# A change to a kernel

A Trainium2 kernel in raw Bass. Each change is traced through the code before it is run; then its result is given, and at the end why.

## The inputs

From the reference program:

~~~python
D_MODEL = 1024
BATCH = 1
SEQ = 256
DEPTH = 2
NSA_HEADS = 8
NSA_KV_GROUPS = 2
NSA_HPG = NSA_HEADS // NSA_KV_GROUPS
NSA_HEAD_DIM = 64
NSA_WIDTH = NSA_HEADS * NSA_HEAD_DIM
NSA_KV_WIDTH = NSA_KV_GROUPS * NSA_HEAD_DIM
NSA_N_KV = 6
CMP_BLOCK = 32
CMP_STRIDE = 16
SEL_BLOCK = 64
SEL_TOP_N = 16
WINDOW = 512
NSA_QBLOCK = 64
POOL_WINDOWS = (2, 4, 8, 16)
POOL_GROUPS = len(POOL_WINDOWS)
POOL_WIDTH = D_MODEL - NSA_WIDTH
POOL_GROUP_DIM = POOL_WIDTH // POOL_GROUPS
A_IN = NSA_WIDTH + NSA_N_KV * NSA_KV_WIDTH + 3 * NSA_HEADS + POOL_WIDTH
GLA_HEADS = 4
GLA_KEY_WIDTH = D_MODEL // 2
GLA_VAL_WIDTH = D_MODEL
GLA_DK = GLA_KEY_WIDTH // GLA_HEADS
GLA_DV = GLA_VAL_WIDTH // GLA_HEADS
GLA_GATE_RANK = 16
GLA_TAU = 16.0
GLA_CHUNK = 64
C_IN = 2 * GLA_KEY_WIDTH + 2 * GLA_VAL_WIDTH + GLA_GATE_RANK
D_FF = 4 * D_MODEL
N_EVEN = (DEPTH + 1) // 2
N_ODD = DEPTH // 2
ALPHA = (2 * DEPTH) ** 0.25
BETA = (8 * DEPTH) ** -0.25
LN_EPS = 1e-5
MASK_VALUE = -1e30
DEPTH_2 = 1
def setup_inputs(seed=0):
    out = dict(first_inputs(seed))
    for name, value in second_inputs(seed + 1).items():
        if name != "x":
            out[name + "_2"] = value
    return out
def setup_inputs(seed=0):
    import zlib
    import numpy as np
    out = dict(_drawn_inputs(seed))
    spreads = {}
    factors = {'a_cmp_pos': 8.0,
     'a_cmp_b1': 21.903,
     'c_gate_b': 5.487,
     'dn_norm_g_2': 2.846,
     'sgu_ln_g_2': 6.026,
     'sgu_ln_b_2': 37.303,
     'spatial_b_2': 2.9,
     'router_group_b_2': 6.204,
     'router_expert_b_2': 32.968,
     'ln2_b_2': 2.858}
    for name, (base, spread) in spreads.items():
        noise = np.random.default_rng([zlib.crc32(name.encode()), seed]).standard_normal(out[name].shape)
        drawn = base * np.exp(spread * noise) if base else spread * noise
        out[name] = __import__('jax').numpy.asarray(drawn.astype(out[name].dtype))
    for name, factor in factors.items():
        out[name] = (out[name] * factor).astype(out[name].dtype)
    return out
~~~

## The kernel

This version passes the check below. Parts that the changes do not touch are left out, as marked.

~~~python
from contextlib import ExitStack
import concourse.bass as bass
from concourse import mybir
ALU = mybir.AluOpType
ACT = mybir.ActivationFunctionType
AX = mybir.AxisListType
F32 = mybir.dt.float32
BF16 = mybir.dt.bfloat16
F32R = mybir.dt.float32r
P = 128
T = 256
TT = T // P
D = 1024
KT = D // P
BANK = 512
# ... lines 16 to 18 left out
PARTS = 3
# ... lines 20 to 26 left out
NFF = 16
# ... lines 28 to 30 left out
FIRST_SMALL = 16 * 3
LEVELS = 7
def build(nc, A, out):
    def bc(ap, shape):
        return ap.broadcast_to(shape)
    with ExitStack() as ctx:
        def sb(name, shape, dt=F32):
            return ctx.enter_context(nc.sbuf_tensor(name, shape, dt))
        sems = {}
        def S(name):
            if name not in sems:
                sems[name] = ctx.enter_context(nc.semaphore(name))
            return sems[name]
        PS = ctx.enter_context(nc.psum_tensor("PS", [P, 8, BANK], F32))
        ring = sb("ring", [P, RING, PIECE])
# ... lines 46 to 53 stand in the diff
        gb = sb("gb", [P, 2, D])
        ident = sb("ident", [P, P])
        identb = sb("identb", [P, P], BF16)
        maskb = sb("maskb", [P, P], BF16)
        ones = sb("ones", [P, P])
        tri = sb("tri", [P, P])
        tril = sb("tril", [P, P])
        trif = sb("trif", [P, P])
        blk = sb("blk", [P, P])
        lvl = sb("lvl", [P, LEVELS, P], BF16)
        lvl0 = sb("lvl0", [P, P])
        cmk = sb("cmk", [P, TT, 16])
        cma = sb("cma", [P, TT, 16])
        hmask = sb("hmask", [P, 4])
        vec = sb("vec", [P, P])
        cw = sb("cw", [P, P])
        w2c = sb("w2c", [CH, 2, 64])
# ... lines 71 to 73 left out
        n_hi = sb("n_hi", [P, 608], F32R)
        n_lo = sb("n_lo", [P, 608], F32R)
        def narrow_view(t, name):
            o, n = NARROW[name]
            return t[:, o:o + KT * n].rearrange("p (k n) -> p k n", n=n)
        pick = sb("pick", [P, NEXP], F32R)
        c_pair = sb("c_pair", [P, TT, 2, NEXP], F32R)
        c_rows = sb("c_rows", [P, T], F32R)
        brt = sb("brt", [P, 20])
        adt = sb("adt", [P, 2, 8])
        st = sb("st", [P, 96])
        AR = sb("AR", [P, 15500])
        cst = sb("cst", [P, 4])
# ... lines 87 to 133 left out
        n_v = carve(13400, KT, T)
        f_h = carve(0, 4, BANK)
# ... lines 136 to 168 left out
        s_vn = sb("s_vn", [P, 4, P])
        s_abT, e_lgT = carve(11276, T), carve(7984, T)
        s_ab = sb("s_ab", [P, TT, 16])
        s_sc = sb("s_sc", [P, 8, TT, 8])
# ... lines 173 to 179 left out
        def cols(pre, src, c0, n, first=0):
            for i in range(n):
                c = c0 + W * i
                chunks.append(((pre, first + i), [((0, P), src[:, c:c + W].rearrange("(k p) n -> p k n", p=P), (KT, W))]))
        def paired(pre, src, c0, n, first=0):
            for i in range(n):
                c, r = c0 + 2 * W * (i // 2), D // 2 * (i % 2)
                chunks.append(((pre, first + i), [((0, P), src[r:r + D // 2, c:c + 2 * W].rearrange("(k p) n -> p k n", p=P), (KT // 2, 2 * W))]))
# ... lines 188 to 197 left out
        for name, c in (("ak", 768), ("av", 768 + P)):
            chunks.append((name, [(a, aw[:, c + W * a:c + W * a + P].rearrange("(k p) n -> p k n", p=P), (KT, P)) for a in range(2)]))
# ... lines 200 to 204 left out
        def mlp_stream(l):
            w1, w2 = A["mlp_w1"][l], A["mlp_w2"][l]
            for c in range(NFF):
                cols(f"f{l}w1", w1, W * c, 1, c)
                if 0 < c < NFF - 1:
                    rowsof(f"f{l}w2", w2, W * (c - 1), 1, c - 1)
            rowsof(f"f{l}w2", w2, W * (NFF - 2), 2, NFF - 2)
# ... lines 212 to 254 left out
        def colview(t, n):
            return t[:, n, :].rearrange("p (k n) -> p k n", k=KT)
# ... lines 257 to 266 left out
        def claim(pe, name, bank):
            n = used[bank]
            used[bank] += 1
            use[name] = bank, n
            if n:
                pe.wait_ge(S(f"evac{bank}"), n)
            return PS[:, bank, :]
        def close(ins, name, chunk=None):
            bank, n = use[name]
            ins.then_inc(S(f"full{bank}"), 1)
            pieces_for[name] = reached[0]
            filled_by[name] = len(filled)
            if chunk is not None:
                release[chunk] = f"full{bank}", n + 1
        def full(eng, name):
            bank, n = use[name]
            eng.wait_ge(S(f"full{bank}"), n + 1)
            return PS[:, bank, :]
        def evacuated(ins, name):
            ins.then_inc(S(f"evac{use[name][0]}"), 1)
        def read_out(eng, name):
            bank, n = use[name]
            eng.wait_ge(S(f"evac{bank}"), n + 1)
        turn = [0]
        def nxt(lo=0, hi=8):
            turn[0] += 1
            return lo + turn[0] % (hi - lo)
        block = ctx.enter_context(nc.Block())
        @block.tensor
        def _(pe):
# ... lines 297 to 309 left out
            def take_high(chunk):
                m = part[chunk]
                reached[0] = m + 1
                pe.wait_ge(S("hi_split"), m + 1)
                return m % PARTS
            def take_low(chunk):
                pe.wait_ge(S("pieces_split"), part[chunk] + 1)
            def high_products(out, w, x, token, first):
                for i in range(2):
                    a, b = (x[i], w) if token else (w, x[i])
                    mm(out, a, b, start=first and i == 0, stop=False, skip_group_check=True)
            def low_product(out, w, x, token, last):
                a, b = (x[0], w) if token else (w, x[0])
                return mm(out, a, b, start=False, stop=last, skip_group_check=True)
            def products(out, a_hi, a_lo, b_hi, b_lo, first, last):
                mm(out, a_hi, b_hi, start=first, stop=False, skip_group_check=True)
                mm(out, a_hi, b_lo, start=False, stop=False, skip_group_check=True)
                return mm(out, a_lo, b_hi, start=False, stop=last, skip_group_check=True)
            def by_feature(chunk, a_hi=x_hi, a_lo=x_lo, lo=0, hi=8, ready=None):
                n = take_high(chunk)
                wh, wl = colview(w_hi, n), colview(w_lo, n)
                ps = claim(pe, chunk, nxt(lo, hi))
                for m in range(2):
                    for k in range(KT):
                        if m == 0 and k % 2 == 0 and ready is not None:
                            read_out(pe, ready[k // 2])
                        c, o = slice(m * P, (m + 1) * P), slice(m * T, (m + 1) * T)
                        high_products(ps[:, o], wh[:, k, c], (a_hi[:, k, :], a_lo[:, k, :]), False, (m, k) == (0, 0))
                take_low(chunk)
                for m in range(2):
                    for k in range(KT):
# ... lines 341 to 346 stand in the diff
                ps = claim(pe, chunk, nxt(lo, 8))
                for half in range(2):
                    ks = range(KT // 2 * half, KT // 2 * (half + 1))
                    pe.wait_ge(S("hi_split" if half else "first_hi"), 1)
                    for x_ in (x_hi, x_lo):
                        for m in range(2):
                            for k in ks:
                                if m == 0 and k % 2 == 0:
                                    if x_ is x_hi:
                                        pe.wait_ge(S("x0_hi"), k // 2 + 1)
                                    else:
                                        read_out(pe, ready[k // 2])
                                c, o = slice(m * P, (m + 1) * P), slice(m * T, (m + 1) * T)
                                mm(ps[:, o], wh[:, k, c], x_[:, k, :], start=x_ is x_hi and (m, k) == (0, 0), stop=False, skip_group_check=True)
                    pe.wait_ge(S("pieces_split" if half else "first_lo"), 1)
                    for m in range(2):
                        for k in ks:
                            c, o = slice(m * P, (m + 1) * P), slice(m * T, (m + 1) * T)
                            ins = low_product(ps[:, o], wl[:, k, c], (x_hi[:, k, :],), False, k == KT - 1)
                close(ins, chunk, chunk)
            def triples(chunk, bank, token=False):
                n = take_high(chunk)
                wh, wl = colview(w_hi, n), colview(w_lo, n)
                ps = claim(pe, chunk, bank)
                issued = 0
                for low in range(2):
                    if low:
                        take_low(chunk)
                    w_ = wl if low else wh
                    for m in range(2):
                        for k in range(KT):
                            c, o = slice(m * P, (m + 1) * P), slice(m * T, (m + 1) * T)
                            for i, x_ in enumerate((x_hi,) if low else (x_hi, x_lo)):
                                a, b = (x_[:, k, c], w_[:, k, :]) if token else (w_[:, k, c], x_[:, k, :])
                                ins = mm(ps[:, o], a, b, start=(low, m, k, i) == (0, 0, 0, 0), stop=bool(low) and k == KT - 1, skip_group_check=True)
                                issued += 1
                                if issued == 6 * KT:
# ... lines 384 to 387 left out
            def with_norm(chunk, bank, l):
                n = take(chunk)
                wh, wl = colview(w_hi, n), colview(w_lo, n)
                ps = claim(pe, chunk, bank)
                def high(m, b):
# ... lines 393 to 395 left out
                    else:
                        pe.wait_ge(S("x_hi"), l + 1)
                    for k in range(4 * b, 4 * b + 4):
                        if direct and k == 4 * b + 2:
                            pe.wait_ge(S("x_hi_vector"), 3 * l + 2 * m + b + (m == 0))
                        for i, w in enumerate((wh, wl)):
                            mm(ps[:, m * T:(m + 1) * T], x_hi[:, k, m * P:(m + 1) * P], w[:, k, :],
                               start=(m, k, i) == (0, 0, 0), stop=False, skip_group_check=True)
                def low(m, b):
                    pe.wait_ge(S("x_split"), 4 * (l + 1) + 2 * m + b + 1)
                    for k in range(4 * b, 4 * b + 4):
                        ins = mm(ps[:, m * T:(m + 1) * T], x_lo[:, k, m * P:(m + 1) * P], wh[:, k, :],
                                 start=False, stop=k == KT - 1, skip_group_check=True)
# ... lines 409 to 419 left out
            def pair_with_norm(pre, i, l):
# ... lines 421 to 423 left out
                def part(t, b, x_, w, first=False, last=False):
                    for k in range(KT // 2):
                        if x_ is x_hi and k == 2 and (t, b) != (0, 1):
                            pe.wait_ge(S("x_hi_vector"), 3 * l + 2 * t + b + (t == 0))
                        ins = mm(ps[t], x_[:, KT // 2 * b + k, t * P:(t + 1) * P], w[:, k, :], start=first and k == 0,
                                 stop=last and k == KT // 2 - 1, skip_group_check=True)
                    return ins
                def rounded(t, b):
                    if (t, b) == (0, 1):
                        pe.wait_ge(S("x_hi"), l + 1)
                    else:
                        pe.wait_ge(S("x_hi_direct"), 3 * l + 2 * t + b + (t == 0))
                def low(t, b, w):
                    pe.wait_ge(S("x_split"), 4 * (l + 1) + 2 * t + b + 1)
                    return part(t, b, x_lo, w)
                wh, wl = (w[:, n, :].rearrange("p (k n) -> p k n", k=KT // 2) for w in (w_hi, w_lo))
                rounded(0, 0)
                part(0, 0, x_hi, wh, first=True)
                part(0, 0, x_hi, wl)
                low(0, 0, wh)
                yield
                n = take_high(names[1])
                wh_, wl_ = (w[:, n, :].rearrange("p (k n) -> p k n", k=KT // 2) for w in (w_hi, w_lo))
                rounded(0, 1)
                part(0, 1, x_hi, wh_)
                low(0, 1, wh_)
                rounded(1, 0)
                part(1, 0, x_hi, wh, first=True)
                part(1, 0, x_hi, wl)
                spent(low(1, 0, wh), names[0])
                rounded(1, 1)
                part(1, 1, x_hi, wh_)
                low(1, 1, wh_)
                take_low(names[1])
                for t in range(TT):
                    close(part(t, 1, x_hi, wl_, last=True), names[t], names[1] if t else None)
                    filled.append(names[t])
            def pair(pre, i, banks):
                names, ps, issued = ((pre, i), (pre, i + 1)), [None, None], 0
                for half in range(2):
                    n = take_high(names[half])
                    wh, wl = (w[:, n, :].rearrange("p (k n) -> p k n", k=KT // 2) for w in (w_hi, w_lo))
                    for j in range(2):
                        if half == 0:
                            ps[j] = claim(pe, names[j], banks[j])
                        for low in range(2):
                            if low and j == 0:
                                take_low(names[half])
                            for m in range(2):
                                c, o = slice((2 * j + m) * P, (2 * j + m + 1) * P), slice(m * T, (m + 1) * T)
                                for k in range(KT // 2):
                                    last = k == KT // 2 - 1
                                    for h, x_ in enumerate((x_hi,) if low else (x_hi, x_lo)):
                                        ins = mm(ps[j][:, o], (wl if low else wh)[:, k, c], x_[:, KT // 2 * half + k, :],
                                                 start=(half, low, m, k, h) == (0, 0, 0, 0, 0), stop=(half, low) == (1, 1) and last, skip_group_check=True)
# ... lines 479 to 487 left out
            def token_pair(pre, i, banks, a_hi=x_hi, a_lo=x_lo, ready=None):
                names, ps, issued = ((pre, i), (pre, i + 1)), [None, None], 0
                for half in range(2):
                    n = take_high(names[half])
                    wh, wl = (w[:, n, :].rearrange("p (k n) -> p k n", k=KT // 2) for w in (w_hi, w_lo))
                    for j in range(2):
                        if half == 0:
                            ps[j] = claim(pe, names[j], banks[j])
                        c = slice(j * P, (j + 1) * P)
                        for low in range(2):
                            if low and j == 0:
                                take_low(names[half])
                            for k in range(KT // 2):
                                if (low, j) == (0, 0) and k % 2 == 0 and ready is not None:
                                    read_out(pe, ready[(KT // 2 * half + k) // 2])
                                last = low == 1 and k == KT // 2 - 1
                                for h, a_ in enumerate((a_hi,) if low else (a_hi, a_lo)):
                                    ins = mm(ps[j], a_[:, KT // 2 * half + k, c], (wl if low else wh)[:, k, :],
                                             start=(half, low, k, h) == (0, 0, 0, 0), stop=half == 1 and last, skip_group_check=True)
# ... lines 507 to 522 left out
            def by_token(chunk, lo=0, hi=8):
                n = take_high(chunk)
                wh, wl = colview(w_hi, n), colview(w_lo, n)
                ps = claim(pe, chunk, nxt(lo, hi))
                for t in range(TT):
                    for k in range(KT):
                        c = slice(t * P, (t + 1) * P)
                        high_products(ps[:, t * W:(t + 1) * W], wh[:, k, :], (x_hi[:, k, c], x_lo[:, k, c]), True, (t, k) == (0, 0))
                take_low(chunk)
                for t in range(TT):
                    for k in range(KT):
                        c = slice(t * P, (t + 1) * P)
                        ins = low_product(ps[:, t * W:(t + 1) * W], wl[:, k, :], (x_hi[:, k, c],), True, k == KT - 1)
                close(ins, chunk, chunk)
            def row_products(n, k0, t, half, first, last):
                wh, wl = rowview(w_hi, n), rowview(w_lo, n)
                for k in range(2):
                    c, b = slice(t * P, (t + 1) * P), slice(half * BANK, (half + 1) * BANK)
                    ins = products(PS[:, 2 * t + half, :], o_hi[:, k0 + k, c], o_lo[:, k0 + k, c], wh[:, k, b], wl[:, k, b],
                                   first and k == 0, last and k == 1)
                return ins
            def by_rows(chunk, k0, pre, first):
                n = take_high(chunk)
                wh, wl = rowview(w_hi, n), rowview(w_lo, n)
                for low in range(2):
                    if low:
                        take_low(chunk)
                    for t in range(TT):
                        for half in range(2):
                            if first and not low:
                                claim(pe, (pre, t, half), 2 * t + half)
                            for k in range(2):
                                c, b, out = slice(t * P, (t + 1) * P), slice(half * BANK, (half + 1) * BANK), PS[:, 2 * t + half, :]
                                if low:
                                    ins = low_product(out, wl[:, k, b], (o_hi[:, k0 + k, c],), True, False)
                                else:
                                    high_products(out, wh[:, k, b], (o_hi[:, k0 + k, c], o_lo[:, k0 + k, c]), True, first and k == 0)
# ... lines 560 to 588 left out
            def with_x(ps, name):
                pe.wait_ge(S("narrow_split"), 1 if name == "wga" else 2)
                o, n = NARROW[name]
                for k in range(KT):
                    c = slice(o + k * n, o + k * n + ps.shape[0])
                    ins = products(ps, n_hi[:, c], n_lo[:, c], x_hi[:, k, :], x_lo[:, k, :], k == 0, k == KT - 1)
                return ins
            def by_tokens(src, n, raw, pre, lo=0):
                read_out(pe, raw)
                ps = claim(pe, pre, nxt(lo, 8))
# ... lines 599 to 623 left out
            for t in range(TT):
                pe.wait_ge(S(f"x_in{t}"), 16)
                for j in range(4):
                    for k in (2 * j, 2 * j + 1):
                        o = (k - 2 * j) * T + t * P
                        ins = nc.tensor.transpose(PS[:, j, o:o + P], xt[:, t, k * P:(k + 1) * P], ident[:])
# ... lines 630 to 633 left out
            by_feature(("acmp", 0))
# ... lines 635 to 639 left out
            by_feature(("aq", 1))
            by_feature(("au", 0))
# ... lines 642 to 657 left out
            for g in range(2):
                mm(ps[g * 64:g * 64 + 64, 0:15], w2c[:, 0, :], a_g1[:, g * 15:g * 15 + 15], start=True, stop=True, skip_group_check=True)
            for g in range(2):
                ins = mm(ps[:, P + g * 64:P + g * 64 + 64], a_g1v[:, g].rearrange("p i c -> p (i c)"), w2c[:, 1, :], start=True, stop=True, skip_group_check=True)
            close(ins, "ac2")
            by_feature("ak")
# ... lines 664 to 680 left out
            def scores(u):
# ... lines 682 to 685 left out
                mm(ps.rearrange("p (h k) -> p h k", h=nh)[:, :, t * P:nk], identb[:], maskb[:].unsqueeze(1).broadcast_to([P, nh, P]),
                   start=True, stop=False, skip_group_check=True)
                for i in range(nh):
                    head = (h * nh + i)
                    ins = mm(ps[:, i * nk:(i + 1) * nk], a_q[:, head, t * P:(t + 1) * P], a_kk[:, g, a, 0:nk],
                             start=False, stop=True, skip_group_check=True)
# ... lines 692 to 702 left out
            def values(u, n):
# ... lines 704 to 706 left out
                for kb in range(1 + t):
                    o = h * nh * P
                    ins = mm(PS[:, t, o:o + nh * P], a_v2[kb][:, a, 64 * g:64 * g + P],
                             a_T[:, n % 3, kb * nh * P:(kb + 1) * nh * P], start=False, stop=(kb == t), skip_group_check=True)
# ... lines 711 to 723 left out
            for t in range(TT):
                claim(pe, ("o", t), t)
                for g in range(2):
                    for i in range(4):
                        mm(PS[:, t, i * P:(i + 1) * P], a_vc2[:, i, 64 * g:64 * g + P], a_pcT[:, g, t, :],
                           start=(g + i == 0), stop=False, skip_group_check=True)
# ... lines 730 to 740 left out
                for g in (2 * j, 2 * j + 1):
                    ins = mm(ps[:, (g - 2 * j) * T:(g - 2 * j + 1) * T], poolw[:, g, :], a_r[:, g, :], start=True, stop=True)
                close(ins, ("ap", j))
            pe.wait_ge(S("o_split"), TT)
            for i in range(2):
                by_rows(("aout", i), 2 * i, "m0", i == 0)
            steps = last_rows([("aout", 2), ("aout", 3)], 4, "m0", [("o_split", TT + 1), ("o_split", TT + 2)], 0, ("f0w1", 0))
            def feed_forward(l, ln, steps, then):
                advance(steps)
                for c in range(1, NFF):
                    if c == 1:
                        steps = triples((f"f{l}w1", 1), nxt(4, 8))
                        advance(steps, 4)
                        read_out(pe, (f"f{l}w1", 0))
# ... lines 755 to 761 stand in the diff
                return last_rows([(f"f{l}w2", NFF - 2), (f"f{l}w2", NFF - 1)], 2 * ((NFF - 2) % 4), f"m{ln + 1}",
                                 [("hidden", l * NFF + NFF - 1), ("hidden", l * NFF + NFF)], ln + 1, then)
            steps = feed_forward(0, 0, steps, ("gv", 0))
            advance(steps)
            turn[0] += 1
            by_feature(("gq", 0))
            ps = claim(pe, "ga", nxt())
            ins = with_x(ps[:, 0:T], "wsm")
            close(ins, "ga")
            by_feature(("gq", 1))
            read_out(pe, "ga")
            pe.wait_ge(S("gate_w"), 32)
            for t in range(TT):
                ps = claim(pe, ("gz", t), nxt())
                ins = mm(ps, c_a[:, t * P:(t + 1) * P], gw2, start=True, stop=True)
                close(ins, ("gz", t))
            for i in range(2):
                by_feature(("gk", i))
# ... lines 780 to 803 left out
            by_feature(("gr", 0))
# ... lines 805 to 812 left out
            turn[0] += 4
            by_feature(("gr", 1))
# ... lines 815 to 817 left out
            for h in range(4):
                ps = claim(pe, ("go", h), nxt())
                for e in range(2):
                    for t in range(TT):
                        ins = mm(ps[:, e * T + t * P:e * T + (t + 1) * P], c_v[:, t, h * T + e * P:h * T + (e + 1) * P], c_at[:, t, h, :],
                                 start=(t == 0), stop=(t == 0), skip_group_check=True)
                    ins = mm(ps[:, e * T + P:(e + 1) * T], c_S[:, h, e * P:(e + 1) * P], c_q3[:, h, :], start=False, stop=True, skip_group_check=True)
# ... lines 825 to 832 left out
            for i in (2, 3):
                by_feature(("gr", i), lo=4)
# ... lines 835 to 866 left out
            for hb in range(2):
                if hb == 0:
                    turn[0] += 2
# ... lines 870 to 911 left out
                turn[0] += 6
# ... lines 913 to 924 left out
                for l in range(1, LEVELS):
                    if l == 2:
                        turn[0] += 2
# ... lines 928 to 937 left out
                    if l == 1:
                        turn[0] += 2
# ... lines 940 to 1086 left out
        def _(ve):
            v = nc.vector
            steps = [0]
            def after(ins):
                steps[0] += 1
                ins.then_inc(S("vec_step"), 1)
                ve.wait_ge(S("vec_step"), steps[0])
            pieces = [0]
            def split_ahead(n, ahead=PARTS - 1):
                while pieces[0] < min(n + ahead, len(split)):
# ... lines 1097 to 1099 left out
                    v.tensor_tensor(w_lo[:, m % PARTS], ring[:, index[split[m]] % RING], w_hi[:, m % PARTS].bitcast(F32), ALU.subtract)\
                        .then_inc(S("pieces_split"), 1)
            def bank(name, ahead=PARTS - 1):
                split_ahead(pieces_for[name], ahead)
                return full(ve, name)
            def read(name, ahead=PARTS - 1):
                split_ahead(pieces_for[name], ahead)
                read_out(ve, name)
            def flat(ap):
                return ap.rearrange("p a b -> p (a b)")
            def split_operand(src, k):
                h, lo = flat(o_hi[:, k:k + 2]), flat(o_lo[:, k:k + 2])
                after(v.tensor_copy(h, src))
                v.tensor_tensor(lo, src, h.bitcast(F32), ALU.subtract).then_inc(S("o_split"), 1)
            def moments(l, t, alpha, halves=(0, 1)):
                if l:
                    ve.wait_ge(S("xt_ready"), TT * (l - 1) + t + 1)
                for n in halves:
                    ps = bank((f"m{l}", t, n), 1)
                    r = res[:, t, n * BANK:(n + 1) * BANK]
                    evacuated(v.scalar_tensor_tensor(r, xt[:, t, n * BANK:(n + 1) * BANK], alpha, ps, ALU.mult, ALU.add), (f"m{l}", t, n))
                    read((f"m{l}", t, n), 1)
# ... lines 1122 to 1132 left out
            def low_half(l, t, b):
# ... lines 1134 to 1136 left out
                else:
                    ve.wait_ge(S("x_hi"), l + 1)
                ks, ts = slice(4 * b, 4 * b + 4), slice(t * P, (t + 1) * P)
                v.tensor_tensor(x_lo[:, ks, ts], n_v[:, ks, ts], x_hi[:, ks, ts].bitcast(F32), ALU.subtract).then_inc(S("x_split"), 1)
            def affine_half(l, t, b):
                ps = bank((f"nT{l}", t, b, 1), 0 if t else 1)
                ks, ts = slice(4 * b + 2, 4 * b + 4), slice(t * P, (t + 1) * P)
                for i in range(2):
                    k = 4 * b + 2 + i
                    ins = v.tensor_scalar(n_v[:, k, ts], ps[:, i * P:(i + 1) * P], col(f"g{l}", k), col(f"b{l}", k), ALU.mult, ALU.add)
                evacuated(ins, (f"nT{l}", t, b, 1))
                if (t, b) != (0, 1):
                    read_out(ve, (f"nT{l}", t, b, 1))
                    v.tensor_copy(x_hi[:, ks, ts], n_v[:, ks, ts]).then_inc(S("x_hi_vector"), 1)
            def last_norm(l, alpha):
# ... lines 1152 to 1159 left out
                def scaled(t):
                    ve.wait_ge(S("deviation"), n_norm[0] * TT + t + 1)
                    after(v.reciprocal(st[:, 16 * t + 15:16 * t + 16], st[:, 16 * t + 14:16 * t + 15]))
                    for n in range(2):
                        ve.wait_ge(S("centred"), 2 * t + n + 1)
                        v.scalar_tensor_tensor(half(xt, t, n), half(res, t, n), st[:, 16 * t + 15:16 * t + 16], half(gb, 1, n), ALU.mult, ALU.add)\
# ... lines 1166 to 1203 left out
            v.tensor_copy(w_hi[:, 0, halves[0]], ring[:, 0, halves[0]]).then_inc(S("first_hi"), 1)
            for h in range(2):
                for j in (2 * h, 2 * h + 1):
                    ve.wait_ge(S("x0_hi"), j + 1)
                    ps = full(ve, ("xT", j))
                    evacuated(v.tensor_tensor(flat(x_lo[:, 2 * j:2 * j + 2]), ps, flat(x_hi[:, 2 * j:2 * j + 2]).bitcast(F32), ALU.subtract), ("xT", j))
                ve.wait_ge(S("hi_split" if h else "first_hi"), 1)
                v.tensor_tensor(w_lo[:, 0, halves[h]], ring[:, 0, halves[h]], w_hi[:, 0, halves[h]].bitcast(F32), ALU.subtract)\
# ... lines 1212 to 1224 left out
            read(("acmp", 0), 1)
            read("vec", 1)
            for kv in range(2):
                for h in range(2):
                    ins = v.tensor_tensor(a_kb[:, kv, 8 * h:8 * h + 8], a_k2[:, kv, :, 8 * h:8 * h + 120].rearrange("q g (c p) -> q p g c", p=8),
                                          posc[:, kv, 8 * h:8 * h + 8].unsqueeze(2).unsqueeze(3).broadcast_to([P, 8, 2, NCMP]), ALU.add)
# ... lines 1231 to 1242 left out
            v.tensor_tensor(pick[:], ident[:, 0:NEXP], ident[:, NEXP:2 * NEXP], ALU.add)
# ... lines 1244 to 1258 left out
            for g in range(2):
                ins = v.tensor_tensor(sc[:, :, 4 * g:4 * g + 4], ps[:, :, :, NCMP * g:NCMP * g + NCMP],
                                      cma[:, :, 0:NCMP].unsqueeze(2).broadcast_to([P, TT, 4, NCMP]), ALU.add)
            evacuated(ins, "asc")
            read("asc", 1)
# ... lines 1264 to 1267 left out
            after(v.tensor_reduce(csum, sc, AX.X, ALU.add))
            after(v.tensor_scalar(csum, csum, 1e-30, None, ALU.max))
            after(v.reciprocal(csum, csum))
            read("agT", 1)
# ... lines 1272 to 1276 left out
            def maxima(n):
# ... lines 1278 to 1281 left out
                if n >= 4:
                    read(("s", units[n - 4]), 0)
                v.tensor_reduce(m, ps, AX.X, ALU.max, negate=True).then_inc(S("maxima"), 1)
            def weigh(n):
# ... lines 1286 to 1289 left out
                read(("s", units[n]), 0)
# ... lines 1291 to 1297 left out
                if n:
                    weigh(n - 1)
                if n == 1:
                    split_ahead(pieces_for["av"], 1)
            split_ahead(pieces_for["av"])
            for t in range(TT):
                ve.wait_ge(S("attn_hi"), t + 1)
                ps = bank(("o", t)).rearrange("p (i q) -> p i q", i=4)
                c = slice(t * P, (t + 1) * P)
                evacuated(v.tensor_tensor(o_lo[:, 0:4, c], ps, o_hi[:, 0:4, c].bitcast(F32), ALU.subtract), ("o", t))
            read(("o", 1))
            v.memset(cst[:, 2:3], 0.0).then_inc(S("o_split"), TT)
            for j in range(2):
                read(("ap", j))
                split_operand(a_ps[:, j], 4 + 2 * j)
# ... lines 1313 to 1324 stand in the diff
                layer_norm(ln + 1, ALPHA1)
            feed_forward(0, 0)
            ve.wait_ge(S("x_split"), 12)
            after(v.memset(c_a, 1.0))
            ps = bank("ga")
            evacuated(v.tensor_copy(c_a[0:16, :], ps[0:16, 0:T]), "ga")
            for t in range(TT):
                ps = bank(("gz", t))
                ve.wait_ge(S("softplus"), t + 1)
                evacuated(v.scalar_tensor_tensor(c_la[:, t, :], ps, 0.0, c_t1[:, t, :], ALU.min, ALU.subtract), ("gz", t))
            for j in range(2):
                read(("gq", j))
                read(("gk", j))
            for t in range(TT):
                read(("gb", t))
# ... lines 1340 to 1358 left out
            for t in range(TT):
                read(("gatt", t))
# ... lines 1361 to 1365 left out
            for h in range(4):
# ... lines 1367 to 1372 left out
                else:
                    read(("gr", h))
# ... lines 1375 to 1386 left out
            read("ab", 0)
            v.tensor_tensor(y_, s_ab[:, :, 0:8], adt[:, 1:2].broadcast_to([P, TT, 8]), ALU.add).then_inc(S("ab_ready"), 1)
# ... lines 1389 to 1391 left out
            v.tensor_scalar(beta, beta, 1.0, None, ALU.add)
            after(v.scalar_tensor_tensor(y_, y_, 0.0, f_kb, ALU.max, ALU.add))
# ... lines 1394 to 1399 left out
            def gated(hb):
                split_ahead(pieces_for[("dn", hb, 0)], 1)
                ve.wait_ge(S("z_gate"), 4)
                read(("ot", hb, TT - 1))
# ... lines 1404 to 1421 left out
            read("gc", 0)
            v.tensor_tensor(f_kd, glast, gcum, ALU.subtract).then_inc(S("gate_diff"), 1)
            for hb in range(2):
# ... lines 1425 to 1432 left out
                def convolve(n):
                    name = ("qkv"[n // 2], 2 * hb + n % 2)
                    read(name)
# ... lines 1436 to 1439 left out
                    for tap in range(3, -1, -1):
                        for m in range(2):
# ... lines 1442 to 1445 left out
                            else:
                                ins = v.scalar_tensor_tensor(o, x, wt, o, ALU.mult, ALU.add)
# ... lines 1448 to 1473 left out
                def inverse_start(o, x, m, t):
                    after(v.tensor_tensor(o[:, t], x[:, t], four(m), ALU.mult))
                    return v.scalar_tensor_tensor(o[:, t], o[:, t], -1.0, four(ident[:]), ALU.mult, ALU.add)
# ... lines 1477 to 1480 left out
                for t in range(TT):
                    read(("kk", hb, t), 1)
                    inverse_start(s_Ti, s_A, lvl0[:], t)
                for t in range(TT):
                    read(("at", hb, t), 1)
                    v.tensor_tensor(s_Bl[:, t], s_B[:, t], four(lvl[:, 1]), ALU.mult).then_inc(S("first_level"), 1)
                for l in range(1, LEVELS):
                    for t in range(TT):
                        name, o = ("Tl", s_Ti) if l < LEVELS - 1 else ("Rl", s_R)
                        ahead = PARTS - 1 if l > 2 else 1
                        if l > 1:
                            read(("Tl", hb, l - 1, t), ahead)
# ... lines 1493 to 1507 left out
                read(("U", hb, 1), 0)
# ... lines 1509 to 1520 left out
            for t in range(TT):
# ... lines 1522 to 1525 left out
                v.scalar_tensor_tensor(u_v[:, t, :], u_v[:, t, :], st[:, 16 * t + 15:16 * t + 16], res[:, 1, :], ALU.mult, ALU.add)\
# ... lines 1527 to 1550 left out
            for i in range(4):
# ... lines 1552 to 1555 left out
                read(("yg", i))
                v.tensor_tensor(y, y, sg, ALU.add).then_inc(S("y_rows"), 1)
# ... lines 1558 to 1570 left out
            evacuated(v.tensor_tensor(e_lg, ps, brt[:].unsqueeze(1).broadcast_to([P, TT, 20]), ALU.add), "rl")
            read("rl", 1)
# ... lines 1573 to 1590 left out
            after(v.tensor_reduce(sm(5), e_sm[:, 15].rearrange("p t (g j) -> p t j g", g=4), AX.X, ALU.add))
# ... lines 1592 to 1594 left out
            v.tensor_reduce(sm(4, 1), sm(3), AX.X, ALU.add)
            after(v.tensor_reduce(sm(8, 1), sm(7), AX.X, ALU.add))
# ... lines 1597 to 1600 left out
            after(v.scalar_tensor_tensor(sm(5), sm(10), -2.0, sm(7), ALU.mult, ALU.add))
            arg_max(sm(5), 11, 1, 12)
            v.tensor_tensor(sm(9, 1), sm(9, 1), sm(11, 1), ALU.add)
            after(v.tensor_tensor(sm(10), sm(10), sm(12), ALU.add))
# ... lines 1605 to 1613 left out
            for e in range(NEXP):
                if e % 2 == 0:
                    read(("cb", e // 2))
                ps = bank(("eu", e)).rearrange("p (m t) -> p m t", m=2)
                evacuated(v.tensor_tensor(e_uc[:, e % 2], ps, e_cb[:, e:e + 1].broadcast_to([P, 2, T]), ALU.mult), ("eu", e))
                read(("eu", e))
                read(("eg", e) if e else "egT")
                k = 2 * (e % 4)
                after(v.tensor_tensor(e_h[:, e % 2], e_uc[:, e % 2], e_sg[:, e % 2], ALU.mult))
                hi, lo = flat(o_hi[:, k:k + 2]), flat(o_lo[:, k:k + 2])
                after(v.tensor_copy(hi, flat(e_h[:, e % 2])))
                v.tensor_tensor(lo, flat(e_h[:, e % 2]), hi.bitcast(F32), ALU.subtract).then_inc(S("expert_h"), 1)
            last_norm(5, ALPHA2)
        @block.scalar
        def _(act):
            a = nc.scalar.activation
            steps = [0]
            def after(ins):
                steps[0] += 1
                ins.then_inc(S("act_step"), 1)
                act.wait_ge(S("act_step"), steps[0])
            pieces = [0]
            def split_ahead(n, ahead=PARTS - 1):
                while pieces[0] < min(n + ahead, len(split)):
# ... lines 1638 to 1643 left out
                    a(w_hi[:, m % PARTS], ring[:, index[split[m]] % RING], ACT.Copy).then_inc(S("hi_split"), 1)
            def bank(name, ahead=PARTS - 1):
                split_ahead(pieces_for[name], ahead)
                return full(act, name)
            def read(name):
                split_ahead(pieces_for[name])
                read_out(act, name)
            def copy(name, out, in_=None, scale=1.0, func=ACT.Copy):
                ps = bank(name)
                evacuated(a(out, ps if in_ is None else in_(ps), func, scale=scale), name)
# ... lines 1654 to 1665 left out
            def direct_half(l, t, b, ahead=0):
                affine_half(l, t, b, x_hi, ahead).then_inc(S("x_hi_direct"), 1)
            def plain_half(l, t, b):
                evacuated(affine_half(l, t, b, n_v), (f"nT{l}", t, b, 0))
            def layer_norm(l, last=False):
# ... lines 1671 to 1673 left out
                if not last:
# ... lines 1675 to 1678 left out
                    a(x_hi[:, 4:8, 0:P], n_v[:, 4:8, 0:P], ACT.Copy).then_inc(S("x_hi"), 1)
# ... lines 1680 to 1688 left out
            for h in range(2):
                for j in (2 * h, 2 * h + 1):
                    ps = full(act, ("xT", j))
                    a(flat(x_hi[:, 2 * j:2 * j + 2]), ps, ACT.Copy).then_inc(S("x0_hi"), 1)
            half = slice(PIECE // 2, PIECE)
            arrived(act, split[0])
            a(w_hi[:, 0, half], ring[:, 0, half], ACT.Copy).then_inc(S("hi_split"), 1)
            pieces[0] = 1
            def queries(j, ahead):
                ps = bank(("aq", j), ahead).rearrange("p (m t) -> p m t", m=2)
                for half in range(2):
                    ins = a(a_q[64 * j:64 * j + 64, half::2], ps[64 * half:64 * half + 64], ACT.Copy, scale=64.0 ** -0.5)
                evacuated(ins, ("aq", j))
            def pool_input(j):
                ps = bank(("au", j), 1)
                evacuated(a(a_u[0][:, 2 * j:2 * j + 2, 16:16 + T], ps.rearrange("p (a b) -> p a b", a=2), ACT.Copy), ("au", j))
# ... lines 1705 to 1707 left out
            a(n_hi[:, NARROW_PARTS[0]], narrow[:, NARROW_PARTS[0]], ACT.Copy).then_inc(S("narrow_hi"), 1)
# ... lines 1709 to 1722 left out
            for g in range(2):
                ins = a(a_kk[64 * g:64 * g + 64, g], ps[64 * g:64 * g + 64], ACT.Copy)
            evacuated(ins, "ak")
            ps = bank("agT", 1)
            evacuated(a(a_g, ps[:, 0:TT * P].rearrange("p (t n) -> p t n", t=TT)[:, :, 0:24], ACT.Copy), "agT")
            act.wait_ge(S("small"), SMALL)
            a(n_hi[:, NARROW_PARTS[1]], narrow[:, NARROW_PARTS[1]], ACT.Copy).then_inc(S("narrow_hi"), 1)
# ... lines 1730 to 1732 left out
            for t in range(TT):
                ins = a(a_v[t][:, :, 0:3:2, :], ps[:, t * T:(t + 1) * T].rearrange("p (a g n) -> p a g n", a=2, g=2), ACT.Copy)
            evacuated(ins, "av")
            copy("apct", a_pcT.rearrange("p a b c -> p (a b c)"))
# ... lines 1737 to 1749 left out
            for n in range(len(units) + 1):
                if n < len(units):
                    exps(n)
                if n:
                    copy(("t", units[n - 1]), a_T[:, (n - 1) % 3])
            for t in range(TT):
                ps = bank(("o", t)).rearrange("p (i q) -> p i q", i=4)
                a(o_hi[:, 0:4, t * P:(t + 1) * P], ps, ACT.Copy).then_inc(S("attn_hi"), 1)
            for j in range(2):
                ps = bank(("ap", j))
                for g in (2 * j, 2 * j + 1):
                    o = slice((g - 2 * j) * T, (g - 2 * j + 1) * T)
                    ins = a(a_ps[:, j, o], ps[:, o], ACT.Copy, scale=col("pool_scale", g))
                evacuated(ins, ("ap", j))
            layer_norm(0)
            def feed_forward(l, ln):
                ps = bank((f"f{l}w1", 0), 1)
# ... lines 1767 to 1774 stand in the diff
                copy(("gv", t), c_v[:, t, 0:BANK])
            for j in range(2):
                copy(("gq", j), flat(c_q[:, 2 * j:2 * j + 2]), scale=float(P) ** -0.5)
            for t in range(TT):
                ps = bank(("gz", t))
                after(a(c_t1[:, t, :], ps, ACT.Abs))
            for t in range(TT):
                ins = a(c_t1[:, t, :], c_t1[:, t, :], ACT.Exp, scale=-1.0)
            after(ins)
            for t in range(TT):
                a(c_t1[:, t, :], c_t1[:, t, :], ACT.Ln, bias=1.0).then_inc(S("softplus"), 1)
            for j in range(2):
                copy(("gk", j), flat(c_k[:, 2 * j:2 * j + 2]))
            for t in range(TT):
# ... lines 1789 to 1791 left out
            for t in range(TT):
                copy(("gv", 2 + t), c_v[:, t, BANK:])
            copy("gk2", flat(c_k2))
            act.wait_ge(S("xt_ready"), 2 * TT)
            for i in range(2):
                copy(("gr", i), flat(c_r[:, 2 * i:2 * i + 2]))
            split_ahead(pieces_for[("gr", 1)], PARTS)
            for h in range(4):
                ps = bank(("go", h))
                a(flat(c_o[:, 2 * h:2 * h + 2]), ps, ACT.Copy)
# ... lines 1802 to 1805 left out
            for j in range(2):
                read(("gn", j))
# ... lines 1808 to 1812 left out
            for i in (2, 3):
                copy(("gr", i), flat(c_r[:, 2 * i:2 * i + 2]), func=ACT.Silu)
# ... lines 1815 to 1818 left out
            def keep_filled(name):
                while kept[0] < filled_by[name]:
# ... lines 1821 to 1823 left out
                    if what == "uv" and i >= 6:
                        copy(chunk, u_v[:, i % 2, BANK:])
                    elif what in ("z", "gd", "gs"):
# ... lines 1827 to 1829 left out
                        copy(chunk, flat(dst[:, 2 * i:2 * i + 2]))
            def raw(hb, n, ahead=PARTS - 1):
                name = "qkv"[n // 2], 2 * hb + n % 2
                ps = bank(name, ahead)
                evacuated(a(s_raw[:, n % 2, :, 3:3 + T], ps.rearrange("p (a b) -> p a b", a=2), ACT.Copy), name)
# ... lines 1835 to 1842 left out
            def rnorm(what, hb, N, scale, out):
# ... lines 1844 to 1848 left out
                for m in range(N):
                    read((what, hb, m))
                    a(r(m), r(m), ACT.Exp, scale=-0.5).then_inc(S(out), 1)
            def delta_norm(hb):
                split_ahead(pieces_for[("dn", hb, 0)], 1)
                read(("ot", hb, TT - 1))
# ... lines 1855 to 1857 left out
                for j in range(2):
                    k = 4 * hb + 2 * j
                    act.wait_ge(S("dn_gated"), 4 * hb + 2 + j + 1)
                    a(flat(o_hi[:, k:k + 2]), flat(s_on[:, 2 * j:2 * j + 2]), ACT.Copy).then_inc(S("dn_hi"), 1)
            for t in range(TT):
                copy(("uv", 4 + t), u_v[:, t, 0:BANK])
# ... lines 1864 to 1878 left out
            for hb in range(2):
# ... lines 1880 to 1918 left out
                for t in range(TT):
                    copy(("at", hb, t), flat(s_B[:, t]))
# ... lines 1921 to 1923 left out
                for l in range(1, LEVELS):
                    for t in range(TT):
                        copy(("Yl", hb, l, t), flat(s_Y[:, t]))
                    for t in range(TT):
                        copy(("Rt", hb, l, t), flat(s_R[:, t]))
                    keep_filled(("Yl", hb, l, TT - 1))
                for t in range(TT):
                    copy(("U", hb, t), flat(s_U[:, t]))
                copy(("W", hb), flat(s_WT[:, 1]))
                keep_filled(("W", hb))
                if hb == 0:
                    for i in range(4):
                        read(("z", i))
                        z = flat(s_z[:, 2 * i:2 * i + 2])
                        a(z, z, ACT.Silu).then_inc(S("z_gate"), 1)
                for t in range(TT):
                    copy(("ot", hb, t), s_o[:, :, t * P:(t + 1) * P], lambda ps: ps.rearrange("p (h t) -> p h t", h=4))
# ... lines 1941 to 1947 left out
            for i in range(4):
                read(("uv", 4 + i))
                g = u_v[:, i % 2, i // 2 * BANK:(i // 2 + 1) * BANK]
                a(g, g, ACT.Gelu).then_inc(S("v_gelu"), 1)
            def u_half(i):
                copy(("uv", i), u_u[:, i % 2, i // 2 * BANK:(i // 2 + 1) * BANK], func=ACT.Gelu)
# ... lines 1954 to 1959 left out
            for i in range(4):
                read(("gd", i))
# ... lines 1962 to 1964 left out
            for i in range(4):
                read(("gs", i))
# ... lines 1967 to 1970 left out
            for j in range(2):
                copy(("uw", j), flat(u_wT[:, 4 * j:4 * j + 4]))
            for j in range(4):
                ps = bank(("gT", j))
                a(flat(x_hi[:, 2 * j:2 * j + 2]), ps, ACT.Copy).then_inc(S("gated_hi"), 1)
            for j in range(4):
                ps = bank(("yT", j)).rearrange("p (k t) -> p k t", k=4)
                a(o_hi[:, 4 * (j // 2):4 * (j // 2) + 4, j % 2 * P:(j % 2 + 1) * P], ps, ACT.Copy).then_inc(S("y_hi"), 1)
            layer_norm(4)
            copy(("eg", 0), flat(e_sg[:, 1]), func=ACT.Silu)
# ... lines 1981 to 1984 left out
            copy("egT", flat(e_sg[:, 0]))
# ... lines 1986 to 1993 left out
        def _(pool):
            gp = nc.gpsimd
            steps = [0]
            def after(ins):
                steps[0] += 1
                ins.then_inc(S("pool_step"), 1)
                pool.wait_ge(S("pool_step"), steps[0])
# ... lines 2001 to 2028 left out
            gp.tensor_scalar(cma[:], cmk[:], -1.0, -NEG, ALU.add, ALU.mult).then_inc(S("consts"), 1)
# ... lines 2030 to 2060 left out
            def affine(n, l):
                for t in range(TT):
# ... lines 2063 to 2067 left out
                    gp.tensor_tensor(xt[:, t, :], xt[:, t, :], gb[:, 1, :], ALU.add).then_inc(S("xt_ready"), 1)
# ... lines 2069 to 2071 left out
            pool.wait_ge(S("hidden"), 2)
# ... lines 2073 to 2077 left out
            pool.wait_ge(S("hidden"), NFF + 2)
# ... lines 2079 to 2102 left out
        def _(sp):
# ... lines 2104 to 2139 left out
            for n, (name, parts) in enumerate(chunks):
# ... lines 2141 to 2148 left out
                if n == 0:
                    (_, src, _), = parts
                    for h, name in enumerate(("first_weights", "weights0")):
                        dst = ring[:, 0, h * PIECE // 2:(h + 1) * PIECE // 2].rearrange("p (k n) -> p k n", n=W)
                        sp.dma_start(dst, src[:, h * KT // 2:(h + 1) * KT // 2, :]).then_inc(S(name), 16)
# ... lines 2154 to 2187 left out
~~~

## The check

Each version is built for the chip and then run in the instruction-level simulator with its race detector on. The run must end, and the outputs must be finite and agree with the reference within bounds. A version can fail by a data race, a semaphore race, a deadlock, NaN or inf, wrong values, a read of memory that it has not written, or a refusal by the build. The simulator fills memory that was never written with NaN and refuses most reads of bytes that still belong to an earlier tile.

## Change 1, to the kernel above

~~~diff
--- before.py
+++ after.py
@@ -46,8 +46,8 @@
         w_hi = sb("w_hi", [P, PARTS, PIECE], F32R)
         w_lo = sb("w_lo", [P, PARTS, PIECE], F32R)
         xt = sb("xt", [P, TT, D])
-        x_hi = sb("x_hi", [P, KT, T], F32R)
-        x_lo = sb("x_lo", [P, KT, T], F32R)
+        x_both = sb("x_both", [P, 2, KT, T], F32R)
+        x_hi, x_lo = x_both[:, 0], x_both[:, 1]
         o_hi = sb("o_hi", [P, KT, T], F32R)
         o_lo = sb("o_lo", [P, KT, T], F32R)
         res = sb("res", [P, TT, D])
@@ -341,6 +341,20 @@
                         c, o = slice(m * P, (m + 1) * P), slice(m * T, (m + 1) * T)
                         ins = low_product(ps[:, o], wl[:, k, c], (a_hi[:, k, :],), False, k == KT - 1)
                 close(ins, chunk, chunk)
+            def by_feature_twice(chunk, banks):
+                n = take_high(chunk)
+                wh, wl = colview(w_hi, n), colview(w_lo, n)
+                turn[0] += 1
+                names = [(chunk, m) for m in range(2)]
+                for m in range(2):
+                    ps = claim(pe, names[m], banks[m])
+                    for k in range(KT):
+                        mm(ps, wh[:, k, m * P:(m + 1) * P], x_both[:, :, k, :], start=k == 0, stop=False, skip_group_check=True)
+                take_low(chunk)
+                for m in range(2):
+                    for k in range(KT):
+                        ins = low_product(PS[:, banks[m], 0:T], wl[:, k, m * P:(m + 1) * P], (x_hi[:, k, :],), False, k == KT - 1)
+                    close(ins, names[m], chunk if m else None)
             def very_first(chunk, lo, ready):
                 n, reached[0] = part[chunk] % PARTS, part[chunk] + 1
                 wh, wl = colview(w_hi, n), colview(w_lo, n)
@@ -755,7 +769,7 @@
                         turned(f_h[:, 3], ("fT", l))
                         advance(steps)
                     else:
-                        by_feature((f"f{l}w1", c), lo=4, hi=8)
+                        by_feature_twice((f"f{l}w1", c), (4 + 2 * (c % 2), 5 + 2 * (c % 2)))
                     if 0 < c < NFF - 1:
                         pe.wait_ge(S("hidden"), l * NFF + c)
                         by_rows((f"f{l}w2", c - 1), 2 * ((c - 1) % 4), f"m{ln + 1}", c == 1)
@@ -1313,12 +1327,21 @@
             layer_norm(0, ALPHA1)
             def feed_forward(l, ln):
                 for c in range(NFF):
-                    if c == 0:
-                        read(("fT", l), 1)
+                    h, k = f_h[:, c % 4], 2 * (c % 4)
+                    if c < 2:
+                        if c == 0:
+                            read(("fT", l), 1)
+                        else:
+                            read((f"f{l}w1", 1))
+                        after(v.tensor_tensor(h, h, h, ALU.mult))
                     else:
-                        read((f"f{l}w1", c))
-                    h, k = f_h[:, c % 4], 2 * (c % 4)
-                    after(v.tensor_tensor(h, h, h, ALU.mult))
+                        for m in range(2):
+                            ps = bank(((f"f{l}w1", c), m))
+                            ve.wait_ge(S("low_part"), 2 * (l * (NFF - 2) + c - 2) + m + 1)
+                            ins = v.tensor_tensor(h[:, m * T:(m + 1) * T], ps[:, 0:T], h[:, m * T:(m + 1) * T], ALU.add)
+                            evacuated(ins, ((f"f{l}w1", c), m))
+                        read_out(ve, ((f"f{l}w1", c), 1))
+                        after(v.scalar_tensor_tensor(h, h, 0.0, h, ALU.max, ALU.mult))
                     hi, lo = flat(o_hi[:, k:k + 2]), flat(o_lo[:, k:k + 2])
                     after(v.tensor_copy(hi, h))
                     v.tensor_tensor(lo, h, hi.bitcast(F32), ALU.subtract).then_inc(S("hidden"), 1)
@@ -1767,8 +1790,13 @@
                 evacuated(a(f_h[:, 3], ps, ACT.Relu), (f"f{l}w1", 0))
                 ps = bank(("fT", l), 1)
                 evacuated(a(f_h[:, 0], ps, ACT.Copy), ("fT", l))
-                for c in range(1, NFF):
-                    copy((f"f{l}w1", c), f_h[:, c % 4], func=ACT.Relu)
+                copy((f"f{l}w1", 1), f_h[:, 1], func=ACT.Relu)
+                for c in range(2, NFF):
+                    for m in range(2):
+                        ps = bank(((f"f{l}w1", c), m))
+                        if c > 3:
+                            act.wait_ge(S("hidden"), l * NFF + c - 3)
+                        a(f_h[:, c % 4, m * T:(m + 1) * T], ps[:, T:], ACT.Copy).then_inc(S("low_part"), 1)
                 layer_norm(ln + 1)
             feed_forward(0, 0)
             for t in range(TT):
~~~

### Trace

**Step 1. The hunks in order.**
- Buffers: `x_hi` and `x_lo` become slices 0 and 1 of one `x_both` of shape [P, 2, 8, 256] F32R.
- PE helper: `by_feature_twice` claims two banks, names `(chunk, 0)` and `(chunk, 1)`, and bumps `turn[0]` once.
- PE loop: for c = 2..15 the banks are 4,5 (c even) or 6,7 (c odd).
- DVE loop: c < 2 stays as it was. For c ≥ 2 two PSUM adds run, a wait on the new semaphore `low_part` is added, and evacuation moves to DVE.
- ACT loop: for c ≥ 2 it copies columns `T:` of each bank into half of `f_h[:, c % 4]`, waits on `hidden` when c > 3, and increments `low_part`.

**Step 2. Buffer layout.** The two old tensors took 2 · 8 · 256 · 4 = 16384 bytes per partition, and so does the new one, so no space is added. `x_hi` is now an access pattern rather than a tensor. Its printed uses are slices, `.bitcast(F32)` on slices, and `x_ is x_hi`. The identity test compares one Python variable with itself and keeps its meaning. Omitted uses cannot be checked.

**Step 3. Is the wide matmul legal?** `mm(ps, wh[:, k, m * P:(m + 1) * P], x_both[:, :, k, :], ...)` has a moving operand [128, 2, 256], 512 columns, and an output of 512 fp32, one 2 KiB bank. The Trainium skill's PSUM page gives exactly that as the maximum for one matmul. The partition comes from dim 0; the later steps (2048 and 1 elements) stay inside the row. The output is written as [P, 512] against a [P, 2, 256] operand: the element counts agree, and no printed rule demands equal rank. The body of `mm` and the builder's shape test are not visible, so this remains a residual risk.

**Step 4. Arithmetic.** At k = 0 `start` is true and covers the whole bank. Columns 0..255 gather wh·x_hi and 256..511 gather wh·x_lo. `low_product` then adds wl·x_hi into `PS[:, banks[m], 0:T]` with start=False, where the written bits are already set. Each bank holds one group, so m = 1's start clears only its own bank. DVE forms first half + second half, then `max(h, 0) * h`, which is relu squared. The previous path gave relu then square: the same three products, only summed in another order.

**Step 5. Can ACT or DVE read a bank while PE writes it?** m = 0's `close` sits on its last low product. PE then writes bank 5 (or 7) while ACT reads bank 4 (or 6): different banks. ACT's `bank(((f"f{l}w1", c), m))` waits for `full`. Could DVE and ACT read one bank together? DVE also passes `full`, but then waits for `low_part`, which ACT raises on completion of its copy. For l = 0, c = 2: values 1 and 2; c = 9: 15 and 16; c = 15: 27 and 28. For l = 1, c = 2: 2 · 14 + 1 = 29, which follows directly. ACT is the only printed incrementer and its queue is strict FIFO. The two reads are ordered.

**Step 6. Evacuation.** Each use gets exactly one `evac` increment, now on the DVE add. That add comes after ACT's copy through `low_part`, so PE's next `claim` covers both readers. c = 4 claims 4 and 5 again once c = 2 has been added. `full` for the next use cannot rise before that claim, so the waits of ACT and DVE on `full` meet only their own increment. The bank of `(f0w1, 1)` and of `fT` are still evacuated by ACT, and whatever counts stand there are taken up by `used[bank]`.

**Step 7. The f_h slots.** ACT at c = 4 rewrites slot 0 after `hidden` ≥ 1, raised by the final DVE read of chunk 0. At c = 9 it needs 6, which is chunk 5 finished; at c = 15 it needs 12, chunk 11. With l = 1, c = 4 needs 17, correct since chunk 0 there gives 17. For c = 2 slot 2 has no occupant in this loop. For c = 3, slot 3 held the input of the transposes; ACT has already waited for `("fT", l)` to be full, which follows them. An older AR tenant of slot 2 was formerly held off by the wait for w1 chunk 2, and the copy still follows bank m = 0 of that chunk. All PE instructions before it are done too, because matmuls complete in program order.

**Step 8. DVE read after write.** `read_out(ve, ((f"f{l}w1", c), 1))` waits only for the m = 1 add. Is the m = 0 half stale when `h` is read? The add for m = 0 precedes a whole DVE instruction whose completion is awaited, and the VectorE queue is strict FIFO. The skill's VectorE page also notes that one intervening DVE op removes the stale read. The following copy sits behind `after`. Closed by that wait. The inputs are one PSUM tensor and one SBUF tensor, legal for VectorE.

**Step 9. o_hi slots.** DVE writes k = 2 · (c % 4) at chunk c while PE might still read chunk c − 4. PE issues `by_rows` for c − 2 before w1 chunk c, so `full` of m = 0 implies those reads ended. The order survives.

**Step 10. Weight pieces and release.** `pieces_for` is set for both names with the same `reached[0]`. `close(ins, names[m], chunk if m else None)` registers the release on m = 1 only, after every read of `wh` and `wl`. The slot is not freed early. Splitting runs to index i + 2, whose slot was held by i − 1, a piece PE finished before i.

**Step 11. Deadlock.** Could ACT's new `hidden` wait close a cycle? ACT reaches it for c after `full` of chunk c, and PE had waited for `hidden` ≥ l·16 + c − 1 in the iteration before. The required l·16 + c − 3 is therefore already met. DVE at c needs ACT's copy at c; ACT at c needs only DVE's c − 4. PE's claim for c = 5 needs DVE's adds of c = 3, and PE has already waited for `hidden` ≥ 4 at c = 4. After c = 15, `last_rows` waits for `hidden` 15 and 16, both raised by DVE without help from PE beyond w1. No cycle is found.

**Step 12. Names.** For c ≥ 2 the name `(f"f{l}w1", c)` has no `use` entry any more. The printed readers in DVE and ACT use the nested names, and chunk 1 comes from `triples` under its old name. The Pool waits `hidden` 2 and 18 lie at unchanged points. The interior of `last_rows` is left out.

**Step 13. Weighing.** No printed line gives a fault. The riskiest new access is DVE's read of the bank that ACT also reads, closed by `ve.wait_ge(S("low_part"), ...)`. What remains is the rank mismatch in the wide matmul and omitted users of the tensors or names. The forecast is a pass.

Verdict before the run: it passes the check (chance of passing: 82 in 100).

### Result

The version passed the check. It also gave the right result on a Trainium2 chip.

## Why change 1 passed

A near version deadlocked:

~~~text
DeadlockException: Deadlock detected!
simulate(): machine quiescent with 52 timeline(s) still parked — deadlock:
  core 0 I-11292: parked on SemWait { wait: SyncWait { sync_type: semaphore, id: 176, ant_name: Some("ab_ready"), wait_mode: sem_ge_imm, wait_value: Some(1), wait_reg: None }, receive_overhead_ns: 8 }
  core 0 I-12241: parked on SemWait { wait: SyncWait { sync_type: semaphore, id: 182, ant_name: Some("decay_exp"), wait_mode: sem_ge_imm, wait_value: Some(1), wait_reg: None }, receive_overhead_ns: 35 }
[cut]
~~~

From that version to this one:

~~~diff
--- before.py
+++ after.py
@@ -345,4 +345,5 @@
                 n = take_high(chunk)
                 wh, wl = colview(w_hi, n), colview(w_lo, n)
+                turn[0] += 1
                 names = [(chunk, m) for m in range(2)]
                 for m in range(2):
~~~

The easiest place to break is the shared bank rotation. `nxt` does `turn[0] += 1` and returns `lo + turn[0] % (hi - lo)`. Each old `by_feature((f"f{l}w1", c), lo=4, hi=8)` therefore advanced `turn` once, for c = 2 to 15: 14 times per call of the loop. The new helper takes fixed banks 4, 5 or 6, 7 and never calls `nxt`. Its own `turn[0] += 1` restores the 14 steps, so later `nxt` claims, such as those for `("gq", 0)` and `"ga"`, keep their banks.

The near version differs only in lacking that line. One pass then leaves `turn` 14 behind, which is 6 modulo 8 and 2 modulo 4. `claim` waits for the bank's earlier evacuations, so moved banks create new orderings between PE and the engines that evacuate. The run ended quiescent, with one timeline parked on `ab_ready` >= 1. DVE raises that after `read("ab", 0)`, so DVE likely never got past that point. Which claim closes the cycle is not printed, nor is the code that raises `decay_exp`. The rule comes from the code.

Within the loop, the two readers of one bank are ordered by the `low_part` wait, and `f_h` reuse by the `hidden` wait.

The trace in hindsight. The pass was reached without its main reason. Step 1 noted that the helper "bumps `turn[0]` once", but no later step asked what the bump preserves. Step 11 looked for cycles only around the feed-forward loop, and step 13 named the shared bank read as the riskiest place. Steps 5 to 7 do close the local risks: their `low_part` values 15, 16, 27, 28 and 29 and their `hidden` values 1, 6, 12 and 17 recount correctly.

Step 10 rests on left-out lines: splitting runs before the wait for `full`, and the slot wait inside `split_ahead` is not printed. Step 3's doubt about the operand's rank is settled by the build and by the correct chip result; step 12's about omitted users of the names is settled for this run.

To carry over. When a change replaces a call that advances a shared bank counter with fixed banks, count the advances and check that later claims still get the same banks. A deadlock search limited to the edited loop misses this.
